# A change to a kernel

A Trainium2 kernel in raw Bass. Each change is traced through the code before it is run; then its result is given, and at the end why.

## The inputs

From the reference program:

~~~python
D_MODEL = 1024
BATCH = 1
SEQ = 1024
DEPTH = 1
DEC_BATCH = 8
DEC_SEQ = 1
PAST_LEN = 8192
PAGE_SIZE = 128
N_MEM = 256
CHUNK = 64
CONV_W = 4
EPS = 1e-6
GDN_HEADS = 8
GDN_DK = 128
GDN_DV = 128
GDN_QK = GDN_HEADS * GDN_DK
GDN_V = GDN_HEADS * GDN_DV
GDN_CONV_CH = 2 * GDN_QK + GDN_V
SSM_DINNER = 2 * D_MODEL
SSM_HEADDIM = 64
SSM_HEADS = SSM_DINNER // SSM_HEADDIM
SSM_GROUPS = 8
SSM_DSTATE = 128
SSM_BC = SSM_GROUPS * SSM_DSTATE
SSM_CONV_CH = SSM_DINNER + 2 * SSM_BC
X_HEADS = 4
X_HEADDIM = D_MODEL // X_HEADS
D_FF = 4 * D_MODEL
IN_SPLITS = (GDN_CONV_CH, GDN_V, GDN_HEADS, GDN_HEADS, SSM_DINNER, SSM_CONV_CH, SSM_HEADS, D_MODEL, D_MODEL)
IN_COLS = GDN_CONV_CH + GDN_V + 2 * GDN_HEADS + SSM_DINNER + SSM_CONV_CH + SSM_HEADS + 2 * D_MODEL
kernel_name = "hybrid_gdn_ssd_memxattn_step"
~~~

The reference program's inputs, by name, type and shape:

~~~text
x_prompt: float32 [1, 1024, 1024]
x_sample: float32 [8, 1, 1024]
mem_prompt: float32 [1, 256, 1024]
state_gdn_conv: float32 [1, 8, 3, 3072]
state_gdn: float32 [1, 8, 8, 128, 128]
state_ssm_conv: float32 [1, 8, 3, 4096]
state_ssm: float32 [1, 8, 32, 64, 128]
cache_mem_k: float32 [1, 8, 256, 4, 256]
cache_mem_v: float32 [1, 8, 256, 4, 256]
g_mix: float32 [1, 1024]
w_in: float32 [1, 1024, 12336]
gdn_conv_w: float32 [1, 4, 3072]
gdn_A_log: float32 [1, 8]
gdn_dt_bias: float32 [1, 8]
gdn_norm_w: float32 [1, 128]
w_gdn_up: float32 [1, 1024, 1024]
ssm_conv_w: float32 [1, 4, 4096]
ssm_conv_b: float32 [1, 4096]
ssm_dt_bias: float32 [1, 32]
ssm_A_log: float32 [1, 32]
ssm_D: float32 [1, 32]
ssm_norm_w: float32 [1, 2048]
w_ssm_up: float32 [1, 2048, 1024]
w_out: float32 [1, 1024, 1024]
g_mem: float32 [1, 1024]
w_mk: float32 [1, 1024, 1024]
w_mv: float32 [1, 1024, 1024]
g_x: float32 [1, 1024]
w_cq: float32 [1, 1024, 1024]
w_co: float32 [1, 1024, 1024]
g_ff: float32 [1, 1024]
w_ff_up: float32 [1, 1024, 4096]
w_ff_down: float32 [1, 4096, 1024]
g_final: float32 [1024]
~~~

## The kernel

This version passes the check below. Parts that the changes do not touch are left out, as marked.

~~~python
from contextlib import ExitStack
import concourse.bass as bass
from concourse import mybir
F32 = mybir.dt.float32
F32R = mybir.dt.float32r
ALU = mybir.AluOpType
ACT = mybir.ActivationFunctionType
AX_X = mybir.AxisListType.X
P = 128
def wait(eng, sem, value):
    if isinstance(value, int) and value <= 0:
        return
    eng.wait_ge(sem, value)
class Banks:
# ... lines 15 to 27 left out
    def before(self, name, it=0):
        b, n = self.place[name]
        return self.base[b] + it * self.per[b] + n
    def after(self, name, it=0):
# ... lines 32 to 35 left out
def rounded(ap):
    return ap.bitcast(F32R)
class Lane:
    def __init__(self, eng, sem):
        self.eng, self.sem, self.n = eng, sem, 0
    def step(self, ins):
# ... lines 42 to 53 left out
def hybrid_step(nc, io):
# ... lines 55 to 57 left out
    NT = T + NB
    KT = D // P
    NC = T // P
    NG = 3
    GW = NT // NG
    GH_N = io["state_gdn"].shape[2]
# ... lines 64 to 85 left out
    with ExitStack() as ctx:
        place = {}
        def sb(name, cols, rows=P):
            place[name] = (nc.sbuf_base + 31) // 32 * 32
            return ctx.enter_context(nc.sbuf_tensor(name, [rows, cols], F32))
        def sem(name):
            return ctx.enter_context(nc.semaphore(name))
# ... lines 93 to 101 left out
        d_oa = scratch("d_oa", [GH_N, P, NT])
        d_gateb = scratch("d_gateb", [KT, P, NT])
# ... lines 104 to 112 left out
        def table(cols):
# ... lines 114 to 130 left out
        arena = sb("arena", AR)
        WH_AT = (AR - 2 * KT * P) // 8 * 8
        XH_AT = WH_AT - KT * NT
        xh = overlay("xh", "arena", XH_AT, KT * NT).rearrange("p (k t) -> p k t", k=KT)
        xl = overlay("xl", "xn", 0, KT * NT).rearrange("p (k t) -> p k t", k=KT)
        whe = [overlay(f"whe{i}", "arena", WH_AT + i * KT * P, KT * P) for i in range(2)]
        wle = [overlay(f"wle{i}", f"slab{i}", 0, KT * P) for i in range(2)]
        cut = [0]
        def carve(cols):
            a = cut[0]
            cut[0] += cols
            assert cut[0] <= AR, cut[0]
            return arena[:, a:a + cols]
        psum = ctx.enter_context(nc.psum_tensor("psum", [P, 8, 512], F32))
        slab_loaded = [sem(f"slab_loaded{i}") for i in range(2)]
        proj_full = sem("proj_full")
        proj_taken = sem("proj_taken")
        bank_full = {b: sem(f"bank_full{b}") for b in range(3, 8)}
        bank_taken = {b: sem(f"bank_taken{b}") for b in range(3, 8)}
        phase_done = sem("phase_done")
# ... lines 151 to 167 left out
        qkv_ready = sem("qkv_ready")
        gate_ready = sem("gate_ready")
        cw_ready, hs_ready = sem("cw_ready"), sem("hs_ready")
# ... lines 171 to 178 stand in the diff
            [sem(f"{n}{i}") for i in range(2)] for n in ("gateb_stored", "gateb_loaded"))
        sum_taken = sem("sum_taken")
        mg_ready, mg_stored = sem("mg_ready"), [sem(f"mg_stored{i}") for i in range(2)]
# ... lines 182 to 218 left out
        cut[0] = 0
# ... lines 220 to 242 left out
        cut[0] = XH_AT
# ... lines 244 to 246 left out
        cut[0] = 0
# ... lines 248 to 272 left out
        raw_at = XH_AT - (3 * (NT + 3) + 6 * NT + 3 * 29)
        assert cut[0] <= raw_at and setup_end <= raw_at, (cut[0], raw_at, setup_end)
        cut[0] = raw_at
# ... lines 276 to 281 left out
        assert cut[0] <= XH_AT
        cut[0] = 0
        oah, oal = (overlay(n, "arena", i * KT * NT, KT * NT).rearrange("p (k t) -> p k t", k=KT)
# ... lines 285 to 293 stand in the diff
        sconv = [carve(NT) for _ in range(4)]
        zraw, zs = [carve(NT) for _ in range(2)], [carve(NT) for _ in range(2)]
        stnh = carve(NT)
# ... lines 297 to 305 left out
        assert cut[0] <= XH_AT, (cut[0], XH_AT)
        shs = overlay("shs", "gb8", 0, 4 * NC * HPG)
        assert place["bb8"] == place["gb8"] + 4 * GH_N * NB and 2 * GH_N * NB == 4 * NC * HPG
        tcut[0] = 0
        srw = table(4 * P)
        stf = srw[:, 0:2 * P]
        ytmp = [table(2 * P) for _ in range(2)]
        bc8 = table(2 * P)[0:NB, :]
        SST = [table(2 * P), gh[:, 0:2 * P]]
        shx, snw, ecs = table(2 * 17), table(2), table(NC * HPG)
        scw = table(4 * 29).rearrange("p (u r) -> p u r", u=4)
        ssq, srn = table(NC), table(NC)
        xdts, ysm, y8, sq8, r8, z8 = (table(2 * NB) for _ in range(6))
        assert tcut[0] <= (7 + NB) * P
        cut[0] = 0
# ... lines 321 to 341 left out
        M_N, XH_N = io["cache_mem_k"].shape[2], io["cache_mem_k"].shape[3]
# ... lines 343 to 345 left out
        cut[0] = KT * NT
# ... lines 347 to 369 left out
        def part(buf, at_, n):
# ... lines 371 to 389 left out
        cut[0] = KT * NT
# ... lines 391 to 411 left out
        names = ["rw", "tk0", "tk1", "s8", "tv0", "tv1",
                 "kk0", "kk1", "qk0", "qk1", "tq0", "tq1", "t8", "y0", "y1"]
        for S in range(1, 4):
            for kind in ("p", "xa", "xb", "xc", "yt"):
                names += [f"{kind}{S}_{j}" for j in range(2)]
# ... lines 417 to 420 left out
            names += [(f"vn{c}", 3 + c % 2), (f"su{c}", 5 + c % 2)]
        names += ["ks", "v8", "oo0", "oo1", "od", "n8", "to0", "to1"]
        gdn_plan = Banks(setup_plan.next_base(), names)
# ... lines 424 to 431 stand in the diff
        for c in range(NC):
            snames += [(f"su{c}", 5 + c % 2), (f"y{c}", 3 + c % 2)] + ([(f"tz{c // 2}", 7)] if c % 2 else [])
        snames += [("fs", 7), "bb0", "bb1", "cc0", "cc1", "n8", "to0", "to1", "to2", "to3"]
        ssm_plan = Banks(gdn_plan.next_base(GH_N), snames)
        SFILL = {"rw": 8, "tb": 8, "tx": 16, "cb": 24, "scan": 8, "fs": 8, "decode": 0, "norm": 16}
        SSTEPS = ["rw", "tb", "tx", "cb"] + [f"scan{c}" for c in range(NC)] + ["fs", "decode", "norm"]
        def sfills(step):
            n = lambda s: SFILL[s.rstrip("0123456789")]
            i = SSTEPS.index(step)
            return sum(n(s) for s in SSTEPS[:i]), sum(n(s) for s in SSTEPS[:i + 1])
        KV_N, MEM_T = 2 * KT, 2 * MT
        KFILL = {"cb": 12, "decode": 28, "norm": 16}
        KSTEPS = ["cb"] + [f"scan{c}" for c in range(NC)] + ["fs", "decode", "norm"]
        def kfills(step):
            i = KSTEPS.index(step)
            return sum(KFILL.get(s, 8) for s in KSTEPS[:i]), sum(KFILL.get(s, 8) for s in KSTEPS[:i + 1])
        assert kfills("norm")[1] == KV_N * KT
# ... lines 449 to 468 left out
        W_UPA = 4 * GH_N
# ... lines 470 to 474 left out
        A_UPA = 3 * W_UPA
# ... lines 476 to 506 left out
        def _(sp):
            def load_slab(base, it, k, src):
                wait(sp, proj_full, 3 * it + 3 * (base + k - 1))
# ... lines 510 to 566 left out
            sp.drain().then_inc(phase_done, 1)
# ... lines 568 to 584 left out
            def upa_slab(j, u):
                col = j * P + (u // 2 if u < 4 else u - 4) * P
                src = (w_gup[:, :, bass.ds(col, P)] if u >= 4 else
                       w_in[:, :, bass.ds(col + (c_gb if u % 2 else c_ga), P)])
                load_slab(W_UPA, 3 * j, u, src)
            def merged_store(j, i):
                sp.wait_ge(mg_ready, j + i + 1)
                sp.sem_inc(sp_step, 1)
                sp.dma_start(d_mg[bass.ds(j + i, 1)].rearrange("o p t -> p (o t)"), mgst[i]).then_inc(mg_stored[i], 16)
            upa_slab(0, 0)
# ... lines 595 to 609 stand in the diff
                j = pair * 2
                for u in range(4):
                    upa_slab(j, u)
                    if u < 2:
                        merged_store(j - 2, u)
                for u in range(4, 6):
                    upa_slab(j, u)
# ... lines 617 to 634 left out
            def row_stores(g):
                sp.wait_ge(bank_taken[ssm_plan.bank("rw")], ssm_plan.after("rw", g))
# ... lines 637 to 668 left out
            sp.drain().then_inc(phase_done, 1)
# ... lines 670 to 679 left out
            def body(g, first, more, then):
                if not more:
                    sp.wait_ge(proj_full, 3 * W_KV)
# ... lines 683 to 733 left out
            sp.drain().then_inc(phase_done, 1)
# ... lines 735 to 742 left out
            for i in range(2):
                sp.wait_ge(gateb_stored[i], 16 * KT // 2)
                sp.dma_start(tgate2[i], d_gateb[i]).then_inc(gateb_loaded[i], 16)
# ... lines 746 to 762 left out
            def split_slab(base, it, k, src):
                n = base - W_SPLIT + k
                if isinstance(it, int) and it + n < 2:
                    sp.wait_ge(proj_full, 3 * (it + base + k - 1))
# ... lines 767 to 793 left out
            for q in range(FQ_N):
                part_ = slice(q * KT * P, (q + 1) * KT * P)
# ... lines 796 to 809 left out
        def _(pe):
            def hand(plan, name, it, mms):
                b = plan.bank(name)
                wait(pe, bank_taken[b], plan.before(name, it))
# ... lines 814 to 832 left out
            def project(it, base, m0, m1, before, act_in=None, join=()):
                for m in range(m0, m1):
                    u, n, k = m // (3 * KT), m // KT % 3, m % KT
                    if k == 0:
                        if n == 0:
                            pe.wait_ge(slab_loaded[(base + u) % 2], 8 * it + 16 * ((base + u) // 2 + 1))
                        if u not in join:
                            wait(pe, *before(u, n))
# ... lines 841 to 843 left out
                    if k == KT - 1:
                        mm.then_inc(proj_full, 1)
            def project_parts(it, base, m0, m1, before, act_in, ready=None):
                for m in range(m0, m1):
                    u, n, k = m // (3 * KT), m // KT % 3, m % KT
                    if k == 0:
                        if n == 0:
                            pe.wait_ge(wlo_ready, it + (base + u + 1))
                        wait(pe, *before(u, n))
                    if ready is not None:
                        wait(pe, *ready(u, n, k))
                    slot, out = (base + u) % 2, psum[:, n, 0:GW]
                    w_hi, w_lo = (rounded(w[slot][:, k * P:(k + 1) * P]) for w in (whe, wle))
                    a_hi, a_lo = (rounded(a[:, k, n * GW:(n + 1) * GW]) for a in act_in[u])
                    pe.matmul(out, w_hi, a_hi, start=(k == 0), stop=False)
                    pe.matmul(out, w_hi, a_lo, start=False, stop=False)
                    mm = pe.matmul(out, w_lo, a_hi, start=False, stop=(k == KT - 1))
                    if k == KT - 1:
                        mm.then_inc(proj_full, 1)
# ... lines 863 to 889 left out
            for n in range(3):
                hand(setup_plan, f"sc{n}", 0, lambda bk, n=n: (
                    pe.matmul(bk[0:72, 0:GW], wsc[:, k, :], xnv[:, k, n * GW:(n + 1) * GW],
# ... lines 893 to 915 left out
                pe.matmul(bk[:, i * 17:(i + 1) * 17], expand[0:SH_N, i * P:(i + 1) * P], rx[0:SH_N, :],
                          start=True, stop=True) for i in range(SH_N // 2)))
            qkvg(0, 72, 96)
# ... lines 919 to 932 stand in the diff
                fill("rw")
                pe.wait_ge(qkv_ready, 3 * h + 2)
                for j in range(2):
# ... lines 936 to 939 left out
                fill("norm")
# ... lines 941 to 944 left out
                fill("turn")
# ... lines 946 to 955 left out
                fill("kkqk", 0)
# ... lines 957 to 961 left out
                for S in range(1, 4):
                    pe.wait_ge(am_ready, 4 * h + S + 1)
# ... lines 964 to 990 left out
                for c in range(NC):
# ... lines 992 to 1001 left out
                    fill(f"scan{c}", 0)
# ... lines 1003 to 1005 left out
                    if c % 4 == 0:
                        wait(pe, bank_taken[7], G.before(f"ot{j}", h))
                    out = psum[:, 7, (c % 4) * P:(c % 4 + 1) * P]
                    if c:
                        pe.matmul(out, cols(qg, c), Sst[c % 2], start=True, stop=False)
                    mm = pe.matmul(out, cols(dec2, c), vnew[c % 2], start=(c == 0), stop=True)
# ... lines 1012 to 1019 stand in the diff
                    pe.matmul(bk[:, b:b + 1], sdv[:, b, :], kn8[:, b:b + 1], start=True, stop=True)
                    for b in range(NB)))
                taken(G, "ks", h)
                hand(G, "v8", h, lambda bk: [pe.transpose(bk[0:NB, 0:P], v8n, ident[:, :])])
                fill("decode", 0)
# ... lines 1025 to 1035 left out
                fill("decode", 1)
                pe.wait_ge(oscaled, h + 1)
                for j in range(2):
                    hand(G, f"to{j}", h, lambda bk, j=j: (
                        pe.transpose(cols(bk, i), cols(otok, 4 * j + i), ident[:, :]) for i in range(4)))
            body(0, True)
# ... lines 1042 to 1049 stand in the diff
                    if u == 0:
# ... lines 1051 to 1057 stand in the diff
                up_a(pair, False)
            pe.drain().then_inc(phase_done, 1)
            project_parts(0, W_SSM, 0, 24, lambda u, n: (sum_taken, V_UPB + n - 2), [(xh, xl)])
            pe.wait_ge(phase_done, 15)
            G = ssm_plan
            def bcxz(g, m0, m1):
                project_parts(6 * g, W_SSM, m0, m1, lambda u, n: (proj_taken, 18 * g + (A_SSM + 3 * u + n - 2)),
                              6 * [(xh, xl)])
            bcxz(0, 24, 144)
            bT, xT0, xT1, cT = sconv
            def memory_rows():
                pe.wait_ge(memtok_scaled, MT)
                for m in range(MEM_T):
                    t, j, b = m // 2, m % 2, m % 3
                    wait(pe, memt_taken, m - 2)
                    for i in range(4):
                        mm = pe.transpose(psum[:, b, i * P:(i + 1) * P],
                                          memtok[:, t, (4 * j + i) * P:(4 * j + i + 1) * P], ident[:, :])
                    mm.then_inc(memt_full, 1)
            def keys_values(m0, m1):
                for m in range(m0, m1):
                    s, k = m // KT, m % KT
                    if k == 0:
# ... lines 1081 to 1083 left out
                        pe.wait_ge(proj_taken, A_KV + s - 2)
                    mm = pe.matmul(psum[:, s % 3, 0:M_N], slabv[(W_KV + s) % 2][:, k, :], mn[:, k, :],
                                   start=(k == 0), stop=(k == KT - 1))
                    if k == KT - 1:
                        mm.then_inc(proj_full, 3)
            def memory_tokens():
                pe.wait_ge(proj_taken, A_UPB)
# ... lines 1091 to 1099 left out
            def up_half(m):
                pe.wait_ge(slab_loaded[(W_UPB + m) % 2], 16 * ((W_UPB + m) // 2 + 1))
                for n in range(3):
# ... lines 1103 to 1105 left out
                    mm.then_inc(proj_full, 1)
            def split_tile(it, index, hi, lo, before=None, ready=None, start=True, stop=True, bank=0):
                pe.wait_ge(wlo_ready, it + (index + 1 - W_WHOLE))
                slot = index % 2
                for k, n in (((k, n) for k in range(KT) for n in range(3)) if ready is not None else
                             ((k, n) for n in range(3) for k in range(KT))):
                    if k == 0 and before is not None:
                        wait(pe, *before(n))
# ... lines 1114 to 1121 left out
                    if k == KT - 1:
                        mm.then_inc(proj_full, 1)
            def body(g, more):
# ... lines 1125 to 1131 left out
                pe.wait_ge(proj_taken, 18 * g + (A_SSM + 18))
# ... lines 1133 to 1206 left out
            pe.drain().then_inc(phase_done, 1)
# ... lines 1208 to 1235 left out
            def project3(it, base, before, hi, lo, ready=None):
                for u in range(2):
# ... lines 1238 to 1240 left out
                    for n, k in (((n, k) for k in range(KT) for n in range(3)) if by_row else
                                 ((n, k) for n in range(3) for k in range(KT))):
                        if k == 0:
                            wait(pe, *before(u, n))
# ... lines 1245 to 1252 left out
                        if k == KT - 1:
                            mm.then_inc(proj_full, 1)
# ... lines 1255 to 1343 left out
        def _(act):
# ... lines 1345 to 1350 left out
            def evacuate(h, a, z):
                for g in range(a, z):
                    u, n = g // 3, g % 3
                    act.wait_ge(proj_full, 12 * h + g + 1)
                    if u < 3:
                        if n == 0:
                            wait(act, conv_done, 3 * (h - 1) + u + 1)
                        act.activation(raw[u][:, 3 + n * GW:3 + (n + 1) * GW], psum[:, n, 0:GW], ACT.Copy
                                       ).then_inc(proj_taken, 1)
                    else:
                        if n == 0:
                            wait(act, gate_ready, h)
                        act.activation(ggr[:, n * GW:(n + 1) * GW], psum[:, n, 0:GW], ACT.Copy, scale=0.5
                                       ).then_inc(proj_taken, 1)
            def tanh_conv(h, u):
                act.wait_ge(conv_done, 3 * h + u + 1)
                wait(act, tanh_used, 4 * h + u - 1)
                act.activation(tnh[u % 2], conv[u], ACT.Tanh).then_inc(tanh_ready, 1)
            def tanh_gate(h):
                act.wait_ge(proj_taken, 12 * h + 12)
                act.wait_ge(tanh_used, 4 * h + 2)
                act.activation(tnh[1], ggr, ACT.Tanh).then_inc(tanh_ready, 1)
            S0 = setup_plan
            def high_weights(index, place=whe):
                act.wait_ge(slab_loaded[index[1] % 2], 8 * index[0] + 16 * (index[1] // 2 + 1))
                act.activation(rounded(place[index[1] % 2]), slab[index[1] % 2][:, :], ACT.Copy).then_inc(whi_ready, 1)
            def high_x(n):
                part = slice(n * GW, (n + 1) * GW)
                act.activation(rounded(xh[:, :, part]), xnv[:, :, part], ACT.Copy).then_inc(xhi_ready, 1)
# ... lines 1380 to 1425 left out
            act.activation(rows72[64:72, :], raw72[64:72, :], ACT.Exp, scale=-1.0).then_inc(act_to_dve, 1)
# ... lines 1427 to 1453 left out
            high_weights((0, 4))
# ... lines 1455 to 1458 left out
            act.drain().then_inc(phase_done, 1)
# ... lines 1460 to 1468 left out
            def oa_store(h):
                act.wait_ge(oa_ready, h + 1)
                act.dma_start(d_oa[bass.ds(h, 1)].rearrange("o p t -> p (o t)"), oast).then_inc(oa_stored, 16)
            def squares(plan, name, h, sums, j):
                bk = got(plan, name, h)
# ... lines 1474 to 1484 stand in the diff
                wait(act, rw_stored, 32 * h)
                move(G, "rw", h, rwst[0:11, :], lambda bk: bk[0:11, 0:3 * P])
                act.wait_ge(bank_taken[G.bank("rw")], G.after("rw", h))
# ... lines 1488 to 1497 left out
                evac("rw")
                if not first:
# ... lines 1500 to 1504 left out
                act.activation(dec1, dec1, ACT.Exp, scale=-1.0).then_inc(dec_exp, 1)
                act.activation(dec2, dec2, ACT.Exp).then_inc(dec_exp, 1)
                act.activation(gbr, gbr, ACT.Exp).then_inc(eg_ready, 1)
                evac("norm")
                evac("turn")
# ... lines 1510 to 1512 left out
                evac("kkqk")
                if more:
                    high_weights((4 * h, 6))
                for j in range(2):
                    act.wait_ge(bank_taken[G.bank(f"tq{j}")], G.after(f"tq{j}", h))
                for S in range(1, 4):
                    for j in range(2):
                        move(G, f"p{S}_{j}", h, half(Pp, j), lambda bk: bk.rearrange("p (c i) -> p c i", c=4))
                    evac(f"level{2 * S - 1}")
# ... lines 1522 to 1529 stand in the diff
                            ).then_inc(bank_taken[G.bank(f"w{j}")], 1)
                for c in range(NC):
                    move(G, f"vn{c}", h, vnew[c % 2], lambda bk: bk[:, 0:P])
                    if c % 4 == 3:
                        j = c // 4
                        act.wait_ge(rw_stored, 32 * h + 32)
                        act.activation(half(otok, j), got(G, f"ot{j}", h).rearrange("p (c i) -> p c i", c=4), ACT.Copy)
                        squares(G, f"ot{j}", h, osum, j).then_inc(bank_taken[G.bank(f"ot{j}")], 1)
                    evac(f"scan{c}")
                    if more and c in (1, 4, 7):
                        tanh_conv(h + 1, c // 3)
                if more:
                    high_weights((4 * h, 8))
# ... lines 1543 to 1546 left out
                move(G, "n8", h, ro8, lambda bk: bk[:, 0:NB], ACT.Sqrt, scale=1.0 / P, bias=eps[:, :])
                evac("decode")
# ... lines 1549 to 1554 left out
            act.wait_ge(S_stored, 16 * GH_N)
            act.wait_ge(sdec_stored, 16 * GH_N)
            act.wait_ge(rw_stored, 32 * GH_N)
# ... lines 1558 to 1585 stand in the diff
            gates(KT // 2 - 1, False, True)
            for i in range(2):
                act.wait_ge(gateb_stored[i], 16 * KT // 2)
            act.drain().then_inc(phase_done, 1)
            act.wait_ge(phase_done, 15)
            G = ssm_plan
            def evacuate(g, a, z):
                for m in range(a, z):
                    u, n = m // 3, m % 3
                    act.wait_ge(proj_full, 18 * g + (3 * W_SSM + m + 1))
                    if n == 0 and u < 4:
                        wait(act, sconv_done, 4 * (g - 1) + u + 1)
                    elif n == 0:
                        wait(act, z_ready, 2 * (g - 1) + (u - 4) + 1)
                    if u < 4:
                        act.activation(sraw[u][:, 3 + n * GW:3 + (n + 1) * GW], psum[:, n, 0:GW], ACT.Copy
                                       ).then_inc(proj_taken, 1)
                    else:
                        act.activation(zraw[u - 4][:, n * GW:(n + 1) * GW], psum[:, n, 0:GW], ACT.Copy, scale=0.5
                                       ).then_inc(proj_taken, 1)
            def stanh(g, u):
                if u < 4:
                    act.wait_ge(sconv_done, 4 * g + u + 1)
                    wait(act, stanh_used, 4 * g + u)
                    act.activation(stnh, sconv[u], ACT.Tanh).then_inc(stanh_ready, 1)
                else:
                    act.wait_ge(proj_taken, 18 * g + (A_SSM + 3 * u + 3))
# ... lines 1613 to 1615 left out
                    act.activation(zs[u - 4], zraw[u - 4], ACT.Tanh).then_inc(ztanh_ready, 1)
# ... lines 1617 to 1625 left out
            def decays(g, q):
# ... lines 1627 to 1634 left out
                act.activation(tile, tile, ACT.Exp, scale=-1.0).then_inc(sdec_exp, 1)
# ... lines 1636 to 1639 left out
            def memory_squares():
# ... lines 1641 to 1645 left out
                act.activation(mstat[:, :], mstat[:, :], ACT.Sqrt, scale=1.0 / D, bias=eps[:, :]).then_inc(mroot_ready, 1)
# ... lines 1647 to 1650 left out
            def memory_rows():
                for m in range(MEM_T):
                    t, j, b = m // 2, m % 2, m % 3
                    act.wait_ge(memt_full, m + 1)
                    for i in range(4):
                        k = 4 * j + i
                        ins = act.activation(mn[:, k, t * P:(t + 1) * P], psum[:, b, i * P:(i + 1) * P], ACT.Copy,
                                             scale=vt[:, v_mem + k:v_mem + k + 1])
                    ins.then_inc(memt_taken, 1)
            def memory_tokens():
                for m in range(2 * MEM_T):
                    t, j = m % MEM_T // 2, m % 2
                    act.wait_ge(memt_full, MEM_T + m + 1)
                    act.activation((Ktok if m < MEM_T else Vmade)[:, t, j * 512:(j + 1) * 512], psum[:, m % 3, :],
                                   ACT.Copy).then_inc(memt_taken, 1)
            def keys_values(a, z):
                for s in range(a, z):
                    act.wait_ge(proj_full, 3 * (W_KV + s + 1))
                    if s == 0:
                        act.wait_ge(mroot_ready, 1)
                    act.activation((KTm if s < KT else VTm)[:, s % KT * M_N:(s % KT + 1) * M_N], psum[:, s % 3, 0:M_N],
                                   ACT.Copy).then_inc(proj_taken, 1)
            def body(g, first, more, then):
# ... lines 1674 to 1725 left out
                act.activation(ssq, ssq, ACT.Sqrt, scale=1.0 / (2 * P), bias=eps[:, :]).then_inc(yroot_ready, 1)
# ... lines 1727 to 1729 left out
                for c in range(NC):
                    part_ = yt[:, 2 * P * c:2 * P * (c + 1)]
                    act.activation(part_, part_, ACT.Copy, scale=srn[:, c:c + 1]).then_inc(ys_ready, 1)
# ... lines 1733 to 1747 left out
            act.drain().then_inc(phase_done, 1)
# ... lines 1749 to 1757 left out
            def high_part(dst, src, done):
                act.activation(rounded(dst), src, ACT.Copy).then_inc(done, 1)
# ... lines 1760 to 1769 left out
            act.wait_ge(proj_full, 3 * (W_UPB + 2 * KT - 1))
# ... lines 1771 to 1779 left out
            def queries(j, i):
                for n in range(3):
                    act.wait_ge(proj_full, 3 * j + (3 * (W_CQ + i) + n + 1))
                    act.activation(qT[:, bass.ds(j * NT + (i * NT + n * GW), GW)], psum[:, n, 0:GW], ACT.Copy
                                   ).then_inc(proj_taken, 1)
# ... lines 1785 to 1801 left out
            def weights(h, s):
                act.wait_ge(mx_ready, 2 * h + s + 1)
                for i in range(2):
                    bk = got(G, f"sc{i}_{h}{s}")
                    for c in range(2):
                        n = 2 * i + c
                        ins = act.activation(pr[s][:, n, :], bk[:, c * M_N:(c + 1) * M_N], ACT.Exp,
                                             scale=xsc[:, 4 * s + n:4 * s + n + 1], bias=nmx[s][:, n:n + 1],
# ... lines 1810 to 1816 left out
            for h, s in HALVES:
# ... lines 1818 to 1822 left out
                move(G, f"st_{h}{s}", 0, e4[s][0:XH_N, :], lambda bk: bk[0:XH_N, 0:M_N], ACT.Exp,
                     scale=x_scale, bias=mx4[s][0:XH_N, :], accum_out=sm4[s][0:XH_N, :])
                for k in range(2):
                    part_ = (2 * h + k) * NT + s * 512
# ... lines 1827 to 1832 left out
            def relu(j, q):
                for n in range(3):
                    act.wait_ge(proj_full, 3 * j + (3 * (W_FU + 2 * KT * q) + n + 1))
                    act.activation(hA[:, bass.ds(j * NT + n * GW, GW)], psum[:, n, 0:GW], ACT.Relu
                                   ).then_inc(proj_taken, 1)
# ... lines 1838 to 1861 left out
        def _(dve):
# ... lines 1863 to 1874 left out
            def conv_step(y, x, col, i, bias, done):
# ... lines 1876 to 1882 left out
                ins = dve.scalar_tensor_tensor(out=y[:, T:NT], in0=col[:, i:24:3], scalar=col[:, 24 + i:25 + i],
# ... lines 1884 to 1913 left out
            def low_x(n):
                part = slice(n * GW, (n + 1) * GW)
# ... lines 1916 to 1976 left out
            def convolve(h, u, i):
                if i == 0:
                    wait(dve, proj_taken, 12 * h + 3 * u + 3)
# ... lines 1980 to 1997 left out
            dve.drain().then_inc(phase_done, 1)
# ... lines 1999 to 2004 left out
            def body(h, more):
# ... lines 2006 to 2050 left out
                for j in range(2):
                    bk = got(G, f"kk{j}", h)
                    for i in range(4):
                        c = 4 * j + i
                        ins = dve.scalar_tensor_tensor(out=cols(amat, c), in0=cols(bk, i), scalar=bk2[:, c:c + 1],
# ... lines 2056 to 2078 left out
                for c in range(NC):
# ... lines 2080 to 2083 left out
                    else:
# ... lines 2085 to 2087 left out
                        ins = dve.scalar_tensor_tensor(out=new, in0=Sst[c % 2], scalar=dch[:, c:c + 1],
# ... lines 2089 to 2098 left out
                for j in range(2):
                    bk = got(G, f"oo{j}", h)
                    part = sdec[:, j * 512:(j + 1) * 512]
# ... lines 2102 to 2120 left out
                wait(dve, oa_stored, 16 * h)
                dve.tensor_tensor(oast[:, T:NT], o8, ggs[:, T:NT], ALU.mult)
                for j in range(2):
                    bk = got(G, f"to{j}", h)
                    ins = dve.scalar_tensor_tensor(
# ... lines 2126 to 2130 left out
                dve.sem_inc(oa_ready, 1)
# ... lines 2132 to 2135 left out
            dve.drain().then_inc(phase_done, 1)
            dve.wait_ge(phase_done, 10)
            for k in range(KT):
                dve.wait_ge(oah_ready, k + 1)
                dve.tensor_tensor(rounded(oal[:, k, :]), oraw[:, k, :], oah[:, k, :], ALU.subtract
                                  ).then_inc(oal_ready, 1)
            def gated(pair, i, first):
                if not first:
                    dve.wait_ge(mg_stored[i], 16 * pair)
                for n in range(3):
                    dve.wait_ge(proj_full, 18 * pair + (3 * (W_UPA + 4 + i) + n + 1))
                    dve.wait_ge(proj_taken, 12 * pair + (A_UPA + 6 * i + n + 1))
# ... lines 2148 to 2159 left out
            dve.drain().then_inc(phase_done, 1)
# ... lines 2161 to 2170 left out
            def convolve(g, u, i):
                if i == 0:
                    wait(dve, proj_taken, 18 * g + (A_SSM + 3 * u + 3))
# ... lines 2174 to 2195 left out
            def body(g, more):
# ... lines 2197 to 2225 left out
                for q in range(2):
                    dve.tensor_scalar(y8[:, q * NB:(q + 1) * NB], sconv[1 + q][:, T:NT], shx[:, 17 * q + 16:17 * q + 17],
                                      None, ALU.mult)
                    ins = dve.tensor_tensor(xdts[:, q * NB:(q + 1) * NB], sconv[1 + q][:, T:NT],
# ... lines 2230 to 2265 left out
                for c in range(NC):
# ... lines 2267 to 2270 left out
                    else:
# ... lines 2272 to 2275 left out
                        ins = dve.tensor_tensor(new, new, bk[:, 0:2 * P], ALU.add)
# ... lines 2277 to 2283 left out
                    ins = dve.tensor_tensor(y, y, bk[:, 0:2 * P], ALU.add)
# ... lines 2285 to 2306 left out
                for j in range(2):
                    bk = got(G, f"bb{j}", g).rearrange("p (b n) -> p b n", b=4)
                    for q in range(2):
                        part = ssd[:, (q * NB + 4 * j) * P:(q * NB + 4 * j + 4) * P]
# ... lines 2311 to 2314 left out
                for j in range(2):
                    bk = got(G, f"cc{j}", g)
                    for q in range(2):
                        part = ssd[:, (q * NB + 4 * j) * P:(q * NB + 4 * j + 4) * P]
# ... lines 2319 to 2346 left out
            dve.drain().then_inc(phase_done, 1)
            dve.wait_ge(phase_done, 20)
            lane.restart()
            def low_part(lo, raw, hi, ready, count, done):
                dve.wait_ge(ready, count)
                dve.tensor_tensor(rounded(lo), raw, hi, ALU.subtract).then_inc(done, 1)
            def mixed(j, i):
                first = isinstance(j, int) and j == 0
                for n in range(3):
                    if first:
                        dve.wait_ge(proj_full, 3 * (W_UPB + 2 + i) + n + 1)
                    else:
                        dve.wait_ge(proj_full, 6 * j + (3 * (W_UPB + 2 * i + 1) + n + 1))
# ... lines 2360 to 2404 left out
            for k in range(KT):
                for n in range(3):
                    dve.wait_ge(proj_full, 3 * (W_OUT + k) + n + 1)
# ... lines 2408 to 2420 left out
            dve.wait_ge(proj_taken, A_END)
# ... lines 2422 to 2467 left out
            def low_output(h, s):
                for k in range(2):
                    bk = got(G, f"o{k}_{h}{s}")
                    dve.wait_ge(ohi_ready, 4 * h + 2 * s + k + 1)
                    part_ = slice((2 * h + k) * NT + s * 512, (2 * h + k) * NT + s * 512 + 512)
# ... lines 2473 to 2494 left out
            def added(k, wbase):
                for n in range(3):
                    dve.wait_ge(proj_full, 3 * (wbase + k) + n + 1)
                    dst = x1[:, k * NT + n * GW:k * NT + (n + 1) * GW]
                    dve.tensor_tensor(dst, dst, psum[:, n, 0:GW], ALU.add).then_inc(sum_taken, 1)
# ... lines 2500 to 2509 left out
            def square(j, q):
                dve.wait_ge(proj_taken, 3 * j + (A_END + A_Q * q + 3))
# ... lines 2512 to 2519 left out
            for q in range(FQ_N):
# ... lines 2521 to 2532 left out
                if q < FQ_N - 1:
                    with dve.Fori(0, KT) as j:
                        for n in range(3):
                            dve.wait_ge(proj_full, 3 * j + (3 * (W_FU + 2 * KT * q + KT) + n + 1))
                            dst = x1[:, bass.ds(j * NT + n * GW, GW)]
                            dve.tensor_tensor(dst, dst, psum[:, n, 0:GW], ALU.add).then_inc(sum_taken, 1)
# ... lines 2539 to 2556 left out
        def _(pool):
# ... lines 2558 to 2594 left out
            def low_weights(index):
                pool.wait_ge(whi_ready, index[0] + index[1] + 1)
                slot = index[1] % 2
                pool.tensor_tensor(rounded(wle[slot]), slab[slot][:, :], whe[slot], ALU.subtract).then_inc(wlo_ready, 1)
            for index in range(5):
                low_weights((0, index))
            pool.drain().then_inc(phase_done, 1)
            pool.wait_ge(phase_done, SETUP_ENDS)
            G = gdn_plan
            def body(h, more):
                lane.restart()
                low_weights((4 * h, 5))
# ... lines 2607 to 2615 left out
                for S in range(4):
                    if S == 2:
                        pool.wait_ge(bank_full[G.bank("y1")], G.after("y1", h))
                        pool.wait_ge(x0_ready, 2 * h + 2)
                    elif S > 2:
                        pool.wait_ge(bank_full[G.bank("p1_1")], G.after("p1_1", h))
                    waited()
                    pool.tensor_tensor(
                        aml[S % 2].rearrange("p (c i) -> p c i", c=NC), amat.rearrange("p (c i) -> p c i", c=NC),
# ... lines 2625 to 2630 stand in the diff
                pool.tensor_tensor(sdv, sdv, spread(hs8[:, 0:NB]), ALU.mult).then_inc(sd_ready, 1)
                if more:
                    low_weights((4 * h, 8))
            body(0, True)
            with pool.Fori(1, GH_N - 1) as h:
                body(h, True)
# ... lines 2637 to 2643 stand in the diff
                    low_weights((6 * pair, W_UPA + u))
            low_weights((0, W_SSM))
            pool.drain().then_inc(phase_done, 1)
            pool.wait_ge(phase_done, 15)
            lane.restart()
            for index in range(1, 7):
                low_weights((0, W_SSM + index))
            def body(g, more, then):
                lane.restart()
                for index in range(7, 11):
                    if more:
                        low_weights((6 * g, W_SSM + index))
                pool.wait_ge(shx_ready, g + 1)
                pool.wait_ge(ssd_loaded, 32 * g + 32)
                for q in range(2):
                    sv = ssd[:, q * NB * P:(q + 1) * NB * P].rearrange("p (b n) -> p b n", b=NB)
                    ins = pool.tensor_tensor(sv, sv, spread(shx[:, 17 * q + NB:17 * q + 2 * NB]), ALU.mult)
                ins.then_inc(ssd_ready, 1)
                for index in range(11, 12 + then):
                    if more:
                        low_weights((6 * g, W_SSM + index))
# ... lines 2665 to 2669 left out
            pool.drain().then_inc(phase_done, 1)
            pool.wait_ge(phase_done, 20)
            def split(base, it, i):
                slot = i % 2
                pool.wait_ge(slab_loaded[slot], 8 * it + (16 * ((base + i) // 2) + 16))
                pool.wait_ge(proj_full, 3 * it + 3 * (base + i - 1))
                waited()
                do(pool.tensor_scalar(rounded(wh[slot]), slab[slot][:, :], 1.0, None, ALU.mult))
                pool.tensor_tensor(rounded(wl[slot]), slab[slot][:, :], wh[slot], ALU.subtract).then_inc(w_split, 1)
# ... lines 2679 to 2687 left out
            for m in range(2, 2 * KT + KT):
                slot = (W_UPB + m) % 2
                pool.wait_ge(whi_ready, W_UPB + m + 1 - W_WHOLE)
                pool.tensor_tensor(rounded(wle[slot]), slab[slot][:, :], whu[slot], ALU.subtract).then_inc(wlo_ready, 1)
# ... lines 2692 to 2751 left out
~~~

## The check

Each version is built for the chip and then run in the instruction-level simulator with its race detector on. The run must end, and the outputs must be finite and agree with the reference within bounds. A version can fail by a data race, a semaphore race, a deadlock, NaN or inf, wrong values, a read of memory that it has not written, or a refusal by the build. The simulator fills memory that was never written with NaN and refuses most reads of bytes that still belong to an earlier tile. The race detector takes semaphore waits and drains, with what follows from them, as order. Queue order serves between TensorE's matmuls and transposes, except in the row-tile case below; on another engine it does not order a compute instruction's write after an earlier compute instruction's read, whatever the distance. It also counts as data races, when nothing orders them, two engines on one PSUM bank and 32-partition quadrant, reads included; two matmuls from different row tiles of one tiling mode into one bank and quadrant; and two Pool instructions in which different Q7 cores both read or both write the same 16 partitions, the cores being counted from each operand's start partition. A wait on an engine's compute instruction covers its earlier compute instructions. Most reads of SBUF or PSUM bytes last written under another tensor's name are refused, padding included.

## Change 1, to the kernel above

~~~diff
--- before.py
+++ after.py
@@ -171,8 +171,9 @@
         dec_diff, dec_exp, dec_masked, eg_ready = (sem(n) for n in ("dec_diff", "dec_exp", "dec_masked", "eg_ready"))
         am_ready, x0_ready = sem("am_ready"), sem("x0_ready")
         sd_ready = sem("sd_ready")
-        oa_ready, oa_stored, oa_loaded, oah_ready, oal_ready = (
-            sem(n) for n in ("oa_ready", "oa_stored", "oa_loaded", "oah_ready", "oal_ready"))
+        oa_ready, oa_stored, oah_ready, oal_ready = (
+            sem(n) for n in ("oa_ready", "oa_stored", "oah_ready", "oal_ready"))
+        oa_loaded = [sem(f"oa_loaded{i}") for i in range(2)]
         whi_ready, wlo_ready = sem("whi_ready"), sem("wlo_ready")
         xhi_ready, xlo_ready = sem("xhi_ready"), sem("xlo_ready")
         gateb_stored, gateb_loaded = (
@@ -285,9 +286,10 @@
                     for i, n in enumerate(("oah", "oal")))
         carve(KT * NT)
         oraw = carve(KT * NT).rearrange("p (k t) -> p k t", k=KT)
-        tgate = [carve(NT) for _ in range(2)]
+        assert cut[0] <= raw_at
+        cut[0] = raw_at
+        tgate, gbst = zip(*[(carve(NT), carve(NT)) for _ in range(2)])
         mgst = [carve(NT) for _ in range(2)]
-        gbst = [carve(NT) for _ in range(2)]
         assert cut[0] <= XH_AT
         cut[0] = 0
         sraw = [carve(NT + 3) for _ in range(4)]
@@ -424,8 +426,9 @@
         FILL = {"rw": 8, "norm": 8, "turn": 8, "kkqk": 8, "scan": 4, "decode": 8, "level": 4}
         STEPS = ["rw", "norm", "turn", "kkqk"] + [f"level{L}" for L in range(1, 7)] \
             + [f"scan{c}" for c in range(NC)] + ["decode"]
-        def fills(step):
-            n = lambda s: FILL[s.rstrip("0123456789")]
+        LAST_FILL = {"rw": 8, "norm": 6, "turn": 6, "kkqk": 4, "scan": 3, "decode": 0, "level": 0}
+        def fills(step, table=FILL):
+            n = lambda s: table[s.rstrip("0123456789")]
             i = STEPS.index(step)
             return sum(n(s) for s in STEPS[:i]), sum(n(s) for s in STEPS[:i + 1])
         snames = ["rw"] + ["tb0", "tb1", "tx0", "tx1", "tx2", "tx3", "t8", "cb0", "cb1"]
@@ -595,15 +598,15 @@
             upa_slab(0, 1)
             sp.wait_ge(sdec_stored, (GH_N - 1) * 16)
             sd_load(GH_N - 1)
+            upa_slab(0, 2)
+            upa_slab(0, 3)
             sp.drain().then_inc(phase_done, 1)
             sp.wait_ge(phase_done, 10)
-            sp.wait_ge(oa_stored, 16 * GH_N)
-            for part_ in range(2):
-                for k in range(4 * part_, 4 * part_ + 4):
-                    sp.dma_start(oraw[:, k, :], d_oa[k]).then_inc(oa_loaded, 16)
-                    if k % 4 == 3:
-                        sp.wait_ge(oa_loaded, 16 * (k + 1))
-                upa_slab(0, 2 + part_)
+            sp.wait_ge(oa_stored, 16 * (GH_N - 1))
+            for k in range(KT):
+                if k == KT - 1:
+                    sp.wait_ge(oa_stored, 16 * GH_N)
+                sp.dma_start(oraw[:, k, :], d_oa[k]).then_inc(oa_loaded[k // 4], 16)
             upa_slab(0, 4)
             upa_slab(0, 5)
             with sp.Fori(1, KT // 2) as pair:
@@ -919,14 +922,19 @@
             pe.drain().then_inc(phase_done, 1)
             pe.wait_ge(phase_done, SETUP_ENDS)
             G = gdn_plan
+            def gate_steps(m0, m1):
+                project_parts(0, W_UPA, m0, m1, lambda u, n: (
+                    proj_taken, A_UPA + n - 2 if u == 0 else A_UPA + 3 * (u - 1) + n + 1), 4 * [(xh, xl)])
             def body(h, more):
                 def fill(step, part=None):
+                    a, z = fills(step, FILL if more else LAST_FILL)
+                    if part is not None:
+                        mid = (a + z) // 2
+                        a, z = ((a, mid), (mid, z))[part]
                     if more:
-                        a, z = fills(step)
-                        if part is not None:
-                            mid = (a + z) // 2
-                            a, z = ((a, mid), (mid, z))[part]
                         qkvg(h + 1, a, z)
+                    else:
+                        gate_steps(a, z)
                 pe.wait_ge(proj_taken, 12 * h + 12)
                 hand(G, "rw", h, lambda bk: (
                     pe.transpose(bk[0:11, u * P:(u + 1) * P], raw[u][:, T:T + 11], ident[:, :]) for u in range(3)))
@@ -1012,8 +1020,6 @@
                     if c % 4 == 3:
                         mm.then_inc(bank_full[7], 1)
                     fill(f"scan{c}", 1)
-                    if not more:
-                        project_parts(0, W_UPA, 3 * c, 3 * c + 3, lambda u, n: (proj_taken, A_UPA), [(xh, xl)])
                 pe.wait_ge(sd_ready, h + 1)
                 sdv = sdec.rearrange("p (b e) -> p b e", b=NB)
                 hand(G, "ks", h, lambda bk: (
@@ -1042,8 +1048,9 @@
             with pe.Fori(1, GH_N - 1) as h:
                 body(h, True)
             body(GH_N - 1, False)
+            pe.drain().then_inc(phase_done, 1)
+            gate_steps(48, 72)
             pe.wait_ge(oa_ready, GH_N)
-            pe.drain().then_inc(phase_done, 1)
             pe.wait_ge(phase_done, 10)
             def up_a(pair, first):
                 def before(u, n):
@@ -1051,7 +1058,7 @@
                         return sum_taken, 6 * pair + (n - 2)
                     return (sum_taken, 6 * pair + (n + 1)) if u == 5 else (
                         proj_taken, 12 * pair + (A_UPA + 3 * (u - 1) + n + 1))
-                project_parts(6 * pair, W_UPA, 24 if first else 0, 6 * 24, before, 4 * [(xh, xl)] + 2 * [(oah, oal)],
+                project_parts(6 * pair, W_UPA, 72 if first else 0, 6 * 24, before, 4 * [(xh, xl)] + 2 * [(oah, oal)],
                               (lambda u, n, k: (oal_ready, k + 1 if u == 4 and n == 0 else 0)) if first else None)
             up_a(0, True)
             with pe.Fori(1, KT // 2) as pair:
@@ -1474,11 +1481,22 @@
                 for i in range(4):
                     ins = act.activation(cols(Pp, 4 * j + i), cols(bk, i), ACT.Square, accum_out=sums[:, 4 * j + i:4 * j + i + 1])
                 return ins
+            def gate_tile(pair, u, n):
+                tg = (gbst if u % 2 else tgate)[u // 2]
+                act.wait_ge(proj_full, 18 * pair + (3 * (W_UPA + u) + n + 1))
+                act.activation(tg[:, n * GW:(n + 1) * GW], psum[:, n, 0:GW], ACT.Tanh, scale=0.5).then_inc(proj_taken, 1)
+                if u % 2 and n == 2:
+                    act.wait_ge(proj_taken, 12 * pair + (A_UPA + 3 * u + 3))
+                    act.dma_start(d_gateb[bass.ds(2 * pair + u // 2, 1)].rearrange("o p t -> p (o t)"), gbst[u // 2]
+                                  ).then_inc(gateb_stored[u // 2], 16)
             def body(h, first, more):
                 def evac(step):
+                    a, z = fills(step, FILL if more else LAST_FILL)
                     if more:
-                        a, z = fills(step)
                         evacuate(h + 1, a // 8, z // 8)
+                    else:
+                        for m in range(a // 8, z // 8):
+                            gate_tile(0, m // 3, m % 3)
                 if not first:
                     stores(h - 1)
                 high_weights((4 * h, 5))
@@ -1522,8 +1540,8 @@
                     for j in range(2):
                         move(G, f"yt{S}_{j}", h, half(Y, j), lambda bk: bk.rearrange("p (c i) -> p c i", c=4))
                     evac(f"level{2 * S}")
-                    if more and S == 3:
-                        high_weights((4 * h, 7))
+                    if S == 3:
+                        high_weights((4 * h, 7 if more else 6))
                 for j in range(2):
                     bk = got(G, f"w{j}", h)
                     act.mul(half(wtn, j), bk.rearrange("p (c i) -> p c i", c=4), -1.0
@@ -1558,28 +1576,24 @@
             act.drain().then_inc(phase_done, 1)
             act.wait_ge(phase_done, 10)
             def gates(pair, first, last):
-                for u in range(6):
+                def outputs_high(part_):
+                    act.wait_ge(oa_stored, 16 * GH_N)
+                    act.wait_ge(oa_loaded[part_], 16 * 4)
+                    for k in range(4 * part_, 4 * part_ + 4):
+                        act.activation(rounded(oah[:, k, :]), oraw[:, k, :], ACT.Copy).then_inc(oah_ready, 1)
+                for u in range(2 if first else 0, 6):
                     for n in range(3):
                         if u < 4:
-                            tg = (gbst if u % 2 else tgate)[u // 2]
                             if n == 0 and not first:
                                 if u % 2:
                                     act.wait_ge(gateb_stored[u // 2], 16 * pair)
                                 else:
                                     act.wait_ge(mg_ready, 2 * pair + (u // 2 - 1))
-                            act.wait_ge(proj_full, 18 * pair + (3 * (W_UPA + u) + n + 1))
-                            ins = act.activation(tg[:, n * GW:(n + 1) * GW], psum[:, n, 0:GW], ACT.Tanh, scale=0.5)
-                            ins.then_inc(proj_taken, 1)
-                        if n == 0 and not (first and u == 0):
+                            gate_tile(pair, u, n)
+                        if n == 0:
                             high_weights((6 * pair, W_UPA + u + 1))
-                    if u < 4 and u % 2:
-                        act.wait_ge(proj_taken, 12 * pair + (A_UPA + 3 * u + 3))
-                        act.dma_start(d_gateb[bass.ds(2 * pair + u // 2, 1)].rearrange("o p t -> p (o t)"), gbst[u // 2]
-                                      ).then_inc(gateb_stored[u // 2], 16)
-                    if first and u < 2:
-                        for k in range(4 * u, 4 * u + 4):
-                            act.wait_ge(oa_loaded, 16 * (4 * u + 4))
-                            act.activation(rounded(oah[:, k, :]), oraw[:, k, :], ACT.Copy).then_inc(oah_ready, 1)
+                        if first and (u, n) in ((2, 2), (3, 0)):
+                            outputs_high(u - 2)
             gates(0, True, False)
             with act.Fori(1, KT // 2 - 1) as pair:
                 gates(pair, False, False)
@@ -2625,6 +2639,8 @@
                         per_chunk(cols(lvl, S), NC), ALU.mult).then_inc(am_ready, 1)
                     if more and S in (2, 3):
                         low_weights((4 * h, 4 + S))
+                    elif S == 3:
+                        low_weights((4 * h, 6))
                 pool.wait_ge(hs_ready, h + 1)
                 pool.wait_ge(sdec_loaded, 16 * h + 16)
                 sdv = sdec.rearrange("p (b e) -> p b e", b=NB)
@@ -2637,7 +2653,7 @@
             body(GH_N - 1, False)
             pool.drain().then_inc(phase_done, 1)
             pool.wait_ge(phase_done, 10)
-            for u in range(2, 6):
+            for u in range(3, 6):
                 low_weights((0, W_UPA + u))
             with pool.Fori(1, KT // 2) as pair:
                 for u in range(6):
~~~

### Trace

1. Hunks in order.
 - Semaphores: `oa_loaded` becomes a pair.
 - Arena: `tgate` and `gbst` are carved interleaved from `raw_at`, then `mgst`.
 - `LAST_FILL` and the `table` argument of `fills`.
 - SP: slabs 2 and 3 of pair 0 are issued before the phase drain; eight `oraw` loads follow without waits between them, the last after `oa_stored` 16*GH_N.
 - PE: `gate_steps` fills the last head; steps 48..72 run after the drain increment; `up_a` starts at 72.
 - ACT: `gate_tile`, evacuations in the last head, `high_weights` index 6 in S==3, `gates` from u=2, `outputs_high`.
 - Pool: `low_weights` index 6 inside the last body; the later loop runs 3..5.

2. LAST_FILL by hand. STEPS are rw 8, norm 6, turn 6, kkqk 4, six levels 0, scan0..7 at 3 each, decode 0. The bounds are rw 0-8, norm 8-14, turn 14-20, kkqk 20-24, levels 24-24, scan c 24+3c to 27+3c, decode 48-48. PE therefore issues steps 0..48, which is slabs u=0 and u=1. ACT tiles a//8..z//8: rw 0-1, norm 1-1, turn 1-2, kkqk 2-3, scan0 3-3 (24, 27), scan1 27-30 3-3, scan2 30-33 gives 3-4, scan3 33-36 4-4, scan4 36-39 4-4, scan5 39-42 4-5, scan6 42-45 5-5, scan7 45-48 5-6. All six tiles of u=0,1 are evacuated, and `gates` starts at u=2. The PE split uses mid: scan (24+27)//2=25, so 24-25 and 25-27, covering everything.

3. PE bank reuse in `gate_steps`. For u=0, n waits for proj_taken A_UPA+n-2; for u≥1, A_UPA+3(u-1)+n+1. With W_UPA=4*GH_N=32 and A_UPA=96, u=0 n=0 needs 94. Bank 0 was last used by tile 93 (zero-based: head 7's u=3 n=0), and count 94 covers its evacuation. n=1 needs 95, n=2 needs 96: consistent. u=1 n needs A_UPA+n+1, the evacuation of u=0 tile n. In the last head `pe.wait_ge(proj_taken, 12 * h + 12)` sits after fill("rw"), as before. No overwrite.

4. Does PE wait for ACT which waits for PE in the last head? u=1 n=0 begins at scan0 step 24 and needs proj_taken 97, made by ACT's evac("rw"), tile 0, done early. Tile completion against ACT order: tile 0 finishes at step 7 in fill("rw"); ACT's evac("rw") follows. Tile 1 ends at step 15 in turn; tile 2 at 23 in kkqk. fill("kkqk",0) and presumably part 1 finish before the solve levels. Tile 3 ends at step 31, in scan2's 30-33: mid 31, so fill part 1 does step 31-33, and ACT evac("scan2") comes after ACT's vn2 move. PE's next dependency on ACT is vnew[c] of scan3, later than that evac; PE's fill does not wait on ACT. No cycle. Tile 5 ends step 47, scan7. Closes.

5. Weights for slab u=0 and u=1 in the last head: project_parts waits `wlo_ready, it + (base+u+1)`, i.e. 33 and 34. Per head low_weights indices are 5,6,7,8 of (4h): for h=6 (more) the last are index 7 and 8, giving slab 4*6+8=32=W_UPA. So slab 32 is split at the end of head 6. In head 7, `low_weights((4 * h, 5))` is slab 33 (W_UPA+1), unconditional; the new index 6 is slab 34 (W_UPA+2). Counts: ACT high_weights (4h,5) makes whi 34; the new (4h,6) in S==3 makes whi 35. Pool waits whi_ready 28+6+1=35. Matches, and the Pool loop resumes at u=3: wlo 36 next. ACT: `gates(0)` begins at u=2, n==0 and calls high_weights u+1=3. Counts are continuous.

6. Slot reuse for slab 34: slot index[1]%2 = 0, shared with slab 32. `high_weights((28,6))` writes whe[0] and Pool writes wle[0]=overlay on slab0 — no: wle overlays the names `slab{i}`, so a load into slab0 and wle[0] are the same bytes. Slab 34's load must wait until PE has finished slab 32: `wait(sp, proj_full, 3*it + 3*(base+k-1))` with base 32, k=2 gives 99, i.e. tiles through u=0 done (96+3). Then slab_loaded 0 releases ACT: wait 8*28+16*(6//2+1)=224+64=288 = 16*18; slab 34 is the 18th even slab (0,2,..,34). whe[0] rewritten after that load, so after PE's reads. Tile 2 of u=0 ends at kkqk, before S==3. Closes with the slab wait.

7. SP can reach that load in time? Before the drain, SP does upa_slab(0,1), then `sp.wait_ge(sdec_stored, (GH_N - 1) * 16)`, sd_load(7), then slabs 2 and 3. Slab 2 needs proj_full 99, which PE reaches in kkqk of head 7. ACT at S==3 of head 7 waits for slab 2, which waits behind `sdec_stored` 112: head 6's decode state store. Who issues it? `stores(h - 1)` at head 7's start on ACT, issued before the wait, as `if not first: stores(h - 1)`. sd_load(7) may wait no more. Slab 1 needs proj_full 96, head 7's projections, finished during head 6. So SP reaches slab 2 without needing ACT beyond stores. Slab 3 needs proj_full 102, made at PE step 47, scan7; nothing in head 7 needs slab 3, and sd_load(7), which decode needs, precedes it. No deadlock. The row stores `rw_stored` of head 7 could be on SP: `act.wait_ge(rw_stored, 32 * h + 32)` at c=3. Any SP side of rows in the GDN phase would lie in left-out lines; slab 2's wait is satisfied in kkqk, so row stores after it would still come before c=3, while slab 3's need of scan7 would block only what follows it, which is the drain.

8. Do gate tiles overwrite live GDN data? `gate_tile` in head 7 writes tgate[0] at raw_at+0..NT and gbst[0] at raw_at+NT..2NT while the GDN phase still runs. `raw_at = XH_AT - (3*(NT+3) + 6*NT + 3*29)`: the region holds raw (3 of NT+3), then 6*NT (conv, tnh, ggr or similar in some order), then 3*29. NT = 1024+8 = 1032; raw spans 3*1035=3105 columns if carved first, so 2NT=2064 covers raw[0] and raw[1] (0..1035, 1035..2070). Head 7's raw is read by DVE's convolve (done by the end of head 6's scans, since conv_done precedes tanh_conv(7,·)) and by PE's rw transposes `raw[u][:, T:T + 11]` in hand "rw" of head 7. gate_tile's first write must follow those.

9. ACT order: `move(G, "rw", h, rwst...)` waits for bank_full of rw, so the PE transposes of all three raw tiles are complete, before evac("rw"). The DVE reads of raw: the conv's T:NT part reads `col`, left out, and conv's last stage for u=0,1 of head 7. Is ACT ordered after DVE? tanh_conv(7,0) and (7,1) at c=1 and 4 of head 6 wait conv_done 3*7+u+1, and ACT then sits after. Raw history (the first 3 columns of raw) is read by the conv only. Closes by conv_done, provided raw is first; the carve lines are left out, but the size expression lists 3*(NT+3) first.

10. And the new tile order has a reason: pairs (tgate0, gbst0) come first so that only raw[0..1] is touched early; tgate[1] starts at 2NT=2064 to 3096, then gbst[1] 3096..4128, mgst 4128..6192, against 9300+ of space; assert to XH_AT holds. tgate[1] covers columns 2064..2070 of raw[1] and raw[2]; written only in `gates` after phase 10. The new `assert cut[0] <= raw_at` on oraw's end: oraw must end at or below raw_at. With oah, oal and oraw at 0..3*KT*NT, raw_at = XH_AT-9384. Setup asserts let raw_at exceed the GDN total, whose tiles are left out, so this assert cannot be totalled here; the old layout already had oraw plus six NT under XH_AT, and the new needs oraw's end plus 9384 ≤ XH_AT against oraw's end plus 6192.

11. SP's oraw loads after phase 10 write arena columns 2*KT*NT.. used by GDN tiles. phase_done 10 needs five drains; PE's drain now comes before gate_steps(48,72), but PE's earlier GDN reads are drained. PE's removed wait `oa_ready` precedes phase wait still. The oast tile is read by ACT's queue DMA `oa_store(7)`: the old SP waited oa_stored 16*GH_N before any load into oraw; the new waits only 112 for k<7. If oast lies under oraw's first seven rows, head 7's store still reads it while loads overwrite it. oast's carve is left out. Similarly tgate/mgst writes: `outputs_high` waits oa_stored 128 before writing oah. That added wait shows oast is considered: it guards oah writes from the in-flight store, so oast lies within reach of oah or elsewhere; gates writing u=2 into tgate[1] come before it, but on raw.

12. Does `oa_stored` serve as a clean count? 112 could be met by parts of store 7 plus store 6: a semaphore race if both are in flight. DVE's `wait(dve, oa_stored, 16 * h)` before writing oast in head h=7 means 112 was reached before oa_ready 8, hence before store 7 is issued. Ordered. For oa_loaded[0], four DMAs, wait 64 full; oa_loaded[1] likewise. No intermediate waits. Good.

13. gateb_stored[0]: the first store is issued in head 7 at u=1, n==2 after proj_taken 96+6=102. Reads of gbst[0] by it; later rewrite waits gateb_stored 16*pair. ACT's waits for S_stored etc. are unaffected. gate_tile(0,1,2) waits its own ACT writes via proj_taken. Good.

14. PE `gate_steps(48,72)` after the drain: u=2, needs wlo_ready 35 from Pool's index 6, and proj_taken 100..102. ACT's tiles come in its body. ACT's oah wait: PE at u=4 needs oal_ready, DVE needs oah_ready, ACT's outputs_high at (2,2) and (3,0). At (3,0) ACT first waits proj_full for tile 9, which PE makes before u=4. high_weights(u+1) at n==0 of u=3 precedes outputs_high. No cycle.

15. Weighed up: the counts, slots and handshakes close. The riskiest access is ACT's early write of tgate[0]/gbst[0] over raw during head 7, closed by the "rw" move's bank_full wait; oast against oraw's first seven rows stays on left-out carves. The forecast is a pass.

Verdict before the run: it passes the check (chance of passing: 77 in 100).

### Result

The version passed the check. It also gave the right result on a Trainium2 chip.

## Why change 1 passed

A near version failed with a data race:

~~~text
RaceCondition: Single-core race (core 0)
WRITE(oah_55) without proper synchronization with prior op READ(arena) that updates oa_stored to 128, but this WRITE only waited on oa_stored >= 112. The prior op is SDMA packets on HWDGE queue of Activation (qActDynamicHW) engines 0,1,2,3,4,5,6,7,8,9,10,11,12,13,14,15 (#40 on engine 0).
Prior Instruction I-13164 : ACT DMACopy wait:S[oa_ready]>=8 out=[dt.float32@d_oa_set+924672:[[1032, 128], [1, 1032]]] in=[dt.float32@arena_set:[[37064, 128], [1, 1032]]] queue=qActDynamicHW mode=Copy oob_is_err=True cce_op=AluOpType.bypass single_packet=False ant_dge_precooked=True  update:S[oa_stored]+=16
[cut]
~~~

From that version to this one:

~~~diff
--- before.py
+++ after.py
@@ -1578,4 +1578,5 @@
             def gates(pair, first, last):
                 def outputs_high(part_):
+                    act.wait_ge(oa_stored, 16 * GH_N)
                     act.wait_ge(oa_loaded[part_], 16 * 4)
                     for k in range(4 * part_, 4 * part_ + 4):
~~~

The change lets SP load seven of the eight `oraw` rows after `sp.wait_ge(oa_stored, 16 * (GH_N - 1))`, which is 112. Before, SP waited for 128 ahead of every load, so ACT's wait on `oa_loaded` also implied that head 7's store had finished. `oa_loaded[0]`, four loads, now says only that 112 was reached.

The place that could break is `outputs_high(0)`. It writes `oah`, laid over the arena from column 0, while head 7's queued DMA may still read `oast`. The near version lacks `act.wait_ge(oa_stored, 16 * GH_N)`. Its message names that pair: the ACT DMACopy to `d_oa` at offset 924672 = 7 × 128 × 1032, and a write of `oah_55` that waited only for 112. ACT issued the DMA itself, but issue is not completion: the Trainium skill's DMA page orders DMA work by the completion semaphore, at its full count. With the line, ACT waits for 128.

The part-0 writes are the likely ones. Part 1 waits for all of `oa_loaded[1]`, whose row-7 load SP issues only after 128. For row 7 of `d_oa` itself, SP's own wait at `k == KT - 1` orders the load after the store. The rule that decides is the checker's, as the message states it. The near version on a chip: not run.

The trace in hindsight. Step 11 decided it: it reads the added wait as guarding `oah` "from the in-flight store". Step 15 then ranks the `tgate[0]`/`gbst[0]` write as riskiest.

False: step 3, "sits after fill("rw")"; the wait for `12 * h + 12` stands before it.

Step 4, "PE's fill does not wait on ACT"; its scan fills wait for `proj_taken` 97, 98 and 99, as that step itself counts.

Step 10, "0..3*KT*NT", and step 11, "2*KT*NT"; `oraw` is carved after one `carve(KT*NT)`, at 8256 to 16512, over `oal`. The message's 37064 columns give `XH_AT` 26760 and `raw_at` 17376, so the assert holds.

Step 11, "PE's removed wait"; the diff keeps `pe.wait_ge(oa_ready, GH_N)` and moves the drain above it.

Steps 4, 7 and 9 rested on left-out lines. The oast doubt settles: a part-0 overlap puts its end below 5160, clear of `oraw`.

To carry over. When a wait on a store's semaphore is lowered so that loads start sooner, check every later writer that relied on it through those loads, and find what orders it after the store, such as a wait for the store's full count, its own or one that it follows through other waits.
